# A change to a kernel

A Trainium2 kernel in raw Bass. Each change is traced through the code before it is run; then its result is given, and at the end why.

## The inputs

From the reference program:

~~~python
D_MODEL = 1024
BATCH = 1
SEQ = 256
DEPTH = 1
GDN_HEADS = 8
GDN_HEAD_DIM = 128
GDN_WIDTH = GDN_HEADS * GDN_HEAD_DIM
SSD_HEADS = 16
SSD_HEAD_DIM = 64
SSD_WIDTH = SSD_HEADS * SSD_HEAD_DIM
SSD_GROUPS = 2
SSD_STATE = 128
BC_WIDTH = SSD_GROUPS * SSD_STATE
MIX_WIDTH = GDN_WIDTH + SSD_WIDTH
CONV_K = 7
CHUNK = 64
N_EXPERTS = 16
EXPERT_FF = 512
EC_FACTOR = 2
EPS = 1e-6
DT_MIN = 1e-3
DT_MAX = 0.1
CONV_CH = 3 * GDN_WIDTH + SSD_WIDTH + 2 * BC_WIDTH
GATE_CH = GDN_WIDTH + SSD_WIDTH
SCALAR_CH = 4 * GDN_HEADS + 2 * SSD_HEADS
PROJ_OUT = CONV_CH + GATE_CH + SCALAR_CH
F32 = jnp.float32
DEPTH_2 = 2
BLOCK = 128
NEG = -1e30
MLA_HEADS = 8
MLA_Q_RANK = 256
MLA_KV_RANK = 128
MLA_NOPE = 64
MLA_ROPE = 32
MLA_V = 64
MLA_WIDTH = MLA_HEADS * MLA_V
ROPE_THETA = 10000.0
SWA_HEADS = 8
SWA_KV_HEADS = 2
SWA_GROUP = SWA_HEADS // SWA_KV_HEADS
SWA_HEAD_DIM = 64
SWA_WINDOW = 128
SWA_WIDTH = SWA_HEADS * SWA_HEAD_DIM
SWA_KV_WIDTH = SWA_KV_HEADS * SWA_HEAD_DIM
N_BRANCH = 3
def setup_inputs(seed=0):
    out = dict(first_inputs(seed))
    for name, value in second_inputs(seed + 1).items():
        if name != "x":
            out[name + "_2"] = value
    return out
def setup_inputs(seed=0):
    import zlib
    import numpy as np
    out = dict(_drawn_inputs(seed))
    spreads = {}
    factors = {'conv_b': 3.408,
     'gdn_norm_w': 4.728,
     'ssd_D': 5.606,
     'ssd_norm_w': 3.967,
     'norm2_w': 3.921,
     'b_ada_2': 2.773,
     'g_q_2': 8.0,
     'g_kv_2': 3.103,
     'sink_2': 28.578,
     'lam_k1_2': 8.0,
     'lam_k2_2': 19.842,
     'lam_q2_2': 2.817,
     'g_sub_2': 3.165}
    for name, (base, spread) in spreads.items():
        noise = np.random.default_rng([zlib.crc32(name.encode()), seed]).standard_normal(out[name].shape)
        drawn = base * np.exp(spread * noise) if base else spread * noise
        out[name] = __import__('jax').numpy.asarray(drawn.astype(out[name].dtype))
    for name, factor in factors.items():
        out[name] = (out[name] * factor).astype(out[name].dtype)
    return out
~~~

## The kernel

This version passes the check below. Parts that the changes do not touch are left out, as marked.

~~~python
import math
from contextlib import ExitStack
import concourse.bass as bass
from concourse import mybir
import numpy as np
P = 128
F32 = mybir.dt.float32
F32R = mybir.dt.float32r
ALU = mybir.AluOpType
ACT = mybir.ActivationFunctionType
AX_X = mybir.AxisListType.X
EPS = 1e-6
T = 256
TT = T // P
D = 1024
DK = D // P
GH, GD = 8, 128
SH, SP_ = 16, 64
SG = 2
# ... lines 20 to 30 left out
NE, CAP, FF = 16, 32, 512
EG = P // CAP
L2 = 2
HM, NOPE, ROPE, VM = 8, 64, 32, 64
QK_M = NOPE + ROPE
HS, KVS, DS = 8, 2, 64
HD, DD = 4, 64
# ... lines 38 to 43 left out
BIAS_W = 3 * P
# ... lines 45 to 64 left out
MODS = 3 * DK
V_GSUB = V_BADA + L2 * MODS
V_C = V_GSUB + L2
class Steps:
    def __init__(self, sem, names):
        self.sem, self.names, self.n = sem, names.split(), 0
    def at(self, name, r=0):
        return r * len(self.names) + self.names.index(name) + 1
    def one(self, name):
        due = self.names[self.n % len(self.names)]
        assert due == name, (due, name)
        self.n += 1
        return 1
# ... lines 78 to 146 left out
def hybrid_kernel(nc, A, out, scratch):
# ... lines 148 to 154 left out
    with ctx:
        def sem(name):
            return ctx.enter_context(nc.semaphore(name))
# ... lines 158 to 163 left out
        bank = [ctx.enter_context(nc.psum_tensor(f"bank{i}", [P, 512], F32)) for i in range(8)]
# ... lines 165 to 172 left out
        xres = sb("xres", TT, D)
# ... lines 174 to 176 left out
        small = sb("small", 64)
# ... lines 178 to 184 left out
        with ExitStack() as st:
# ... lines 186 to 219 left out
            xn = w_hi[0][:].rearrange("p (t d) -> p t d", t=TT)
# ... lines 221 to 254 left out
        bias = sb("bias", HS + HD, BIAS_W, where=post)
# ... lines 256 to 259 left out
        with ExitStack() as st:
# ... lines 261 to 263 left out
            hid = sb("hid", 2, FF, where=st)
            hidT = sb("hidT", 2, FF, where=st)
            routes = sb("routes", 4 * T + TT * NE + 8, where=st)
            f_norm = routes[:, 0:D]
# ... lines 268 to 290 left out
        with ExitStack() as st:
            y = sb("y", TT, D, where=st)
            xn3 = y
# ... lines 294 to 310 left out
            gs = sb("gs", TT, D, where=st)
# ... lines 312 to 344 left out
        def parts(block):
            name, i, k0, nk, c0, n = block
# ... lines 347 to 355 left out
        hi_done, lo_done = Steps(sem("hi_done"), "piece"), Steps(sem("lo_done"), "piece")
# ... lines 357 to 377 left out
        front_pe = Steps(sem("front_pe"), "cols x0 x1 x2 x3 scal cs rows")
        front_act = Steps(sem("front_act"), "rms n0 n1 n2 n3 n4 n5 n6 n7 beta lnd eg ed")
        front_dve = Steps(sem("front_dve"), "cols xn0 xn1 g gc halves rows done")
        masks_in = sem("masks_in")
        margins, front_sz, front_sl = sem("margins"), sem("front_sz"), sem("front_sl")
        conv_pe = Steps(sem("conv_pe"), "pair")
# ... lines 384 to 391 left out
        norm_sq = Steps(sem("norm_sq"), "pair")
        norm_pe = Steps(sem("norm_pe"), "pair")
        norm_act = Steps(sem("norm_act"), "pair")
        norm_dve = Steps(sem("norm_dve"), "pair")
        nat_pe = Steps(sem("nat_pe"), "bank")
        nat_out = Steps(sem("nat_out"), "bank")
        NAT = [(vnat, VT0, t, q) for t in range(TT) for q in range(2)] \
# ... lines 399 to 425 left out
        mix_gdn, mix_ssd = Steps(sem("mix_gdn"), "pair"), Steps(sem("mix_ssd"), "mixed")
# ... lines 427 to 448 left out
        rt_dve = Steps(sem("rt_dve"), "same n3 sums max aff mask sel0 sel1 selw")
        rt_pe = Steps(sem("rt_pe"), "x0 x1 x2 x3 sums logits affT posn")
        rt_pool = Steps(sem("rt_pool"), "lo0 lo1")
        gat_pe = Steps(sem("gat_pe"), "k")
        gat_act = Steps(sem("gat_act"), "k")
        sw_pe = Steps(sem("sw_pe"), "bank")
        sw_dve = Steps(sem("sw_dve"), "bank")
        cmb_bank = [bank[i] for i in (6, 3, 7, 0)]
        ex_pe = Steps(sem("ex_pe"), "gate up hT y0 y1")
# ... lines 458 to 465 stand in the diff
        ln_pe = Steps(sem("ln_pe"), "x0 x1 x2 x3")
        xs_dve, os_dve = Steps(sem("xs_dve"), "x0 x1 x2 x3 y0 y1 y2 y3"), Steps(sem("os_dve"), "bank")
        pj_pe, pj_act = Steps(sem("pj_pe"), "job"), Steps(sem("pj_act"), "job")
        mp_act = Steps(sem("mp_act"), "rms c0 c1")
# ... lines 470 to 482 left out
        w2_dve = Steps(sem("w2_dve"), "x0 x1")
# ... lines 484 to 524 left out
        def _(sp):
            sp.dma_start(xres[:], A["x"][0].rearrange("(t p) d -> p t d", p=P)).then_inc(load_x, 16)
            sp.dma_start(eye[:], A["tri"][:, 0, :]).then_inc(load_eye, 16)
            for i, (name, at, lo, n) in enumerate(ROW_LOADS):
                sp.dma_start(rows[at % P:at % P + n, at // P, :], A[name + "_rows"][lo:lo + n, :]).then_inc(load_rows, 16)
            sp.dma_start(wscal[:], A["w_in"][0].rearrange("(k p) n -> p k n", p=P)[:, :, PROJ - SCAL:PROJ]
                         ).then_inc(load_small, 16)
            for dst, name in ((brow, "dtb"), (arow, "alog"), (drow, "ssd_D")):
                lo = 0
                for part in (A[name] if isinstance(A[name], list) else [A[name]]):
                    n = part.shape[-1]
                    sp.dma_start(dst[:, lo:lo + n], part.to_broadcast([P, n])).then_inc(load_small, 16)
                    lo += n
            for n, (name, _, _, nk, _, w) in enumerate(plan):
                if slot[n] in slot[:n]:
                    sp.wait_ge(*block_free(max(m for m in range(n) if slot[m] == slot[n])))
                if n == n1:
                    sp.wait_ge(mix_ssd.sem, 1)
                if n >= n1 and slot[n] in (RING - 1, IN_MIXED) and slot[n] not in slot[n1:n]:
                    sp.wait_ge(out_pe.sem, 4)
                if n >= n1 and slot[n] == IN_GATES and slot[n] not in slot[n1:n]:
                    sp.wait_ge(mixT_pe.sem, 8)
                if slot[n] == IN_TOKENS:
                    sp.wait_ge(rt_pe.sem, rt_pe.at("sums"))
                if n == n2 + 3:
                    sp.wait_ge(table_out, 16)
                    for q in range(P // COPIES):
                        falling = bass.AP(tensor=tables.tensor, offset=P - 1 - q * COPIES,
                                          ap=[[(HS + HD) * 2 * T - 1, COPIES], [2 * T, HS + HD], [1, BIAS_W]])
                        sp.dma_start(bias[q * COPIES:(q + 1) * COPIES], falling).then_inc(bias_in, 16)
                for i, src in enumerate(parts(plan[n])):
# ... lines 556 to 561 left out
                    sp.dma_start(dst, src).then_inc(landed[slot[n]], 16)
                if n == 0:
                    sp.dma_start(tri[:], A["tri"]).then_inc(load_tri, 16)
                if n == 1:
                    for i in range(2):
                        sp.dma_start(w_r[:, :, i * NE:(i + 1) * NE], A["w_router"][0].rearrange("(k p) e -> p k e", p=P)
                                     ).then_inc(load_router, 16)
                    for src, at, n_rows in LATE_ROW_LOADS:
# ... lines 570 to 576 stand in the diff
                sp.dma_start(out[0, t * P:(t + 1) * P, half * COLW:(half + 1) * COLW], xres[:, t, half * COLW:(half + 1) * COLW]
                             ).then_inc(stored, 16)
            sp.wait_ge(stored, 4 * 16)
        @block.tensor
        def _(pe):
            taken = [0]
            def take(name):
# ... lines 584 to 586 left out
                assert got == name, (got, name)
# ... lines 588 to 593 left out
            def block_read():
                pending.append((used, 1))
            def part_read():
                pending.append((hi_read, 1))
            part = [0]
            def take_split(name):
                n = taken[0]
# ... lines 601 to 610 stand in the diff
                if pending:
                    ins.then_inc(*pending.pop(0))
                return ins
            def mm(o, lhsT, rhs, start=True, stop=True):
                return release(nc.tensor.matmul(o, lhsT, rhs, start=start, stop=stop))
# ... lines 616 to 640 left out
            def conv_tiles(pair, w, j):
                b = pair % 4
                if pair >= 4:
                    pe.wait_ge(conv_in.sem, 2 * (pair - 4) + 2)
# ... lines 645 to 648 left out
                last.then_inc(conv_pe.sem, conv_pe.one("pair"))
# ... lines 650 to 722 left out
            def nat_bank(i):
                dst, t0, t, q = NAT[i]
# ... lines 725 to 752 left out
            pe.wait_ge(front_dve.sem, front_dve.at("done"))
# ... lines 754 to 848 left out
                    last.then_inc(p_.sem, p_.one("S"))
# ... lines 850 to 852 left out
                    pe.wait_ge(a_.sem, a_.at("S", r))
# ... lines 854 to 1027 left out
            combined = [(i, g) for g in range(NE // EG - 1) for i in range(3)] + [(3, g) for g in range(NE // EG - 1)]
            def combine(i, g):
                t, half = i // 2, i % 2
                return mm(cmb_bank[i][:], selwT[:, g, t * P:(t + 1) * P], ysb[g][:, half * 512:(half + 1) * 512],
                          g == 0, g == NE // EG - 1)
            def combine_next():
                if combined[0] == (0, 0):
                    pe.wait_ge(pre_dve.sem, pre_dve.at("f1"))
                if combined[0] == (0, NE // EG - 2):
                    pe.wait_ge(ex_dve.sem, ex_dve.at("y0", NE // EG - 2))
                    pe.wait_ge(ex_act.sem, ex_act.at("y1", NE // EG - 2))
                combine(*combined.pop(0))
            for gi in range(NE // EG):
                if gi:
                    pe.wait_ge(ex_dve.sem, ex_dve.at("h", gi - 1))
                for pair in range(2):
                    for i_block, (name, k0) in enumerate(pair_order(gi * EG + 2 * pair)):
                        o = ("w_gate", "w_up").index(name)
                        w = take(name)
                        for k in range(DK // 2):
                            if gi == pair == 0 and i_block in (0, 2):
                                pe.wait_ge(gat_act.sem, k0 + k + 1)
                            for i in range(2):
                                j = 2 * pair + i
                                e = gi * EG + j
                                last = mm(bank[o][j * CAP:(j + 1) * CAP, :], xsT[:, k0 + k, e * CAP:(e + 1) * CAP],
                                          w[i][:, k, :], k0 + k == 0, k0 + k == DK - 1)
                        block_read()
                        if gi == pair == 0 and i_block == 1:
                            gather(4)
                        if gi == NE // EG - 1:
                            combine_next()
                        if pair and k0:
                            last.then_inc(ex_pe.sem, ex_pe.one(("gate", "up")[o]))
                    if gi == 0 and pair == 0:
# ... lines 1063 to 1072 stand in the diff
                    pe.wait_ge(ex_act.sem, ex_act.at("y1", gi - 1))
                for pair in range(2):
                    for k0 in range(0, FF // P, 2):
                        w = take("w_down")
                        for half in range(2):
                            for k in range(2):
                                for i in range(2):
                                    j = 2 * pair + i
                                    at = (k0 + k) * P + j * CAP
                                    last = mm(bank[4 + half][j * CAP:(j + 1) * CAP, :], hidT[:, gi % 2, at:at + CAP],
                                              w[i][:, k, half * 512:(half + 1) * 512], k0 + k == 0, k0 + k == FF // P - 1)
# ... lines 1084 to 1094 stand in the diff
                return [v[index] for v in pair]
            every = slice(None)
            def job_bank(ahead=0):
                n = pj_pe.n + ahead
                _, j = branch_of(n)
# ... lines 1100 to 1102 left out
            def channel_job(w, n, o):
                for i in range(n // P):
                    for k in range(DK):
                        last = mm3(o[:, i * T:(i + 1) * T], at(w, every, k, slice(i * P, (i + 1) * P)), at(xs, every, k),
                                   k == 0, k == DK - 1)
                last.then_inc(pj_pe.sem, pj_pe.one("job"))
            def gate_sums(w, t, c, o):
                for k in range(DK):
                    last = mm3(o[:, c * T:(c + 1) * T], at(xs, every, k, slice(t * P, (t + 1) * P)), at(w, every, k),
# ... lines 1112 to 1115 left out
            def gate_early(c, t):
                if (c, t) == (0, 0):
                    take_split("w_in_2")
                if t == 0:
                    early[c] = next_part()
# ... lines 1121 to 1123 left out
            def normed_transposes(l, t):
                pe.wait_ge(ln_dve.sem, ln_dve.at(f"xn{t}", l))
                for i in range(2):
                    for j in range(4):
                        k = 4 * i + j
                        last = tr(q4(bank[2 * t + i], j), xn3[:, t, k * P:(k + 1) * P])
                    last.then_inc(ln_pe.sem, ln_pe.one(f"x{2 * t + i}"))
            def first_jobs(l, t, sections):
                pe.wait_ge(xs_dve.sem, xs_dve.at(f"x{2 * t}", l))
                if l:
                    pe.wait_ge(w2_dve.sem, w2_dve.at(f"x{t}", l - 1))
                for ws, (kind, lo, n, _, _) in zip(sections, proj_jobs(0)[t]):
                    o = job_bank()
                    if t == 0:
                        m = take_split("w_in_2")
                    else:
# ... lines 1140 to 1149 stand in the diff
                            part_read()
                        elif ws is sections[1] and c == 0:
                            normed_transposes(l, 1)
                    last.then_inc(pj_pe.sem, pj_pe.one("job"))
            for l in range(L2):
# ... lines 1155 to 1159 left out
                for b in range(3):
# ... lines 1161 to 1164 left out
                    for section in proj_jobs(b)[1:] if b else []:
                        m = take_split("w_in_2")
                        if section[0][0] == "T" and m > 1:
                            for _, _, n, _, _ in section:
                                o = job_bank()
                                channel_job(next_part(), n, o)
# ... lines 1171 to 1233 left out
                            last.then_inc(tq_pe.sem, tq_pe.one("bank"))
# ... lines 1235 to 1307 left out
                        last.then_inc(ot_pe.sem, ot_pe.one("bank"))
# ... lines 1309 to 1325 left out
                        last.then_inc(ot_pe.sem, ot_pe.one("bank"))
# ... lines 1327 to 1331 left out
                    ws = []
# ... lines 1333 to 1352 left out
                        last.then_inc(yt_pe.sem, yt_pe.one("bank"))
                pe.wait_ge(gt_act.sem, groups_end(3 * l + 2))
                ws = []
# ... lines 1356 to 1372 left out
        def _(act):
            n_chain = [0]
            def link(ins):
                n_chain[0] += 1
                ins.then_inc(act_chain, 1)
                act.wait_ge(act_chain, n_chain[0])
            def f(o, i, fn, scale=1.0, bias=0.0, **kw):
                return nc.scalar.activation(o, i, fn, scale=scale, bias=bias, **kw)
            def warm(fn):
                f(small[:, 20:21], one32[:], fn)
            def rms(ssq, r, n):
                return f(r, ssq, ACT.Sqrt, scale=1.0 / n, bias=EPS)
# ... lines 1385 to 1387 left out
            rms(small[:, 0:2], small[:, 2:4], D).then_inc(front_act.sem, front_act.one("rms"))
# ... lines 1389 to 1427 left out
            for n in range(CT):
# ... lines 1429 to 1436 left out
                f(acc[:, i, :], raw[:, i, 0:T], ACT.Identity, scale=cols[:, V_CW + n:V_CW + n + 1],
                  bias=cols[:, V_CB + n:V_CB + n + 1]).then_inc(conv_tap0.sem, 1)
                if n in conv_mine(True):
                    if conv_mine(True).index(n):
                        act.wait_ge(conv_pool.sem, conv_mine(True).index(n))
# ... lines 1442 to 1458 left out
            def nat_copy(i):
                dst, t0, t, q = NAT[i]
# ... lines 1461 to 1465 left out
                f(o, v, ACT.Copy).then_inc(nat_out.sem, 1)
            gate_tile_out(0, 0)
            act.wait_ge(front_dve.sem, front_dve.at("done"))
            for h in range(GH):
# ... lines 1470 to 1472 left out
                for c in range(TT):
                    for d in range(2):
                        i = 2 * c + d
                        last = f(E[h % 4][:, i, :], bank[DECAY[h % 4]][:, i * P:(i + 1) * P], ACT.Exp,
                                 bias=nbias[:, c, d * GH + h:d * GH + h + 1])
# ... lines 1478 to 1493 left out
            def delta_squares(r):
                for s in range(2):
                    h = 2 * r + s
                    act.wait_ge(gdn_dve[s].sem, gdn_dve[s].at("o", r))
                    for t in range(TT):
                        last = f(cT[:, h, t * P:(t + 1) * P], onat[:, t, h * GD:(h + 1) * GD], ACT.Square,
                                 accum_out=small[:, 8 + t * GH + h:9 + t * GH + h])
                return last
            for r in range(GH // 2):
# ... lines 1503 to 1507 left out
                def rows_out(n):
                    act.wait_ge(ada_pe.sem, ada_pe.at("rows", n))
                    f(ntmp[:, n % 2, :], bank[6][:], ACT.Copy).then_inc(ada_act.sem, ada_act.one("rows"))
# ... lines 1511 to 1514 left out
                for s, h, p_, d_, a_, o_ in each():
                    act.wait_ge(p_.sem, p_.at("X5", r))
                    f(X[s], bank[1 + 3 * s][:].rearrange("p (i n) -> p i n", i=4), ACT.Copy).then_inc(a_.sem, a_.one("X5"))
                rows_out(n2_)
                for s, h, p_, d_, a_, o_ in each():
                    act.wait_ge(p_.sem, p_.at("Y6", r))
                    f(Y[s], bank[2 + 3 * s][:].rearrange("p (i n) -> p i n", i=4), ACT.Copy).then_inc(a_.sem, a_.one("Y6"))
# ... lines 1522 to 1526 left out
                    act.wait_ge(p_.sem, p_.at("S", r))
                    f(LT[:, h, 2:4, :], bank[3 * s][:, 0:2 * P].rearrange("p (i n) -> p i n", i=2), ACT.Copy
                      ).then_inc(a_.sem, a_.one("S"))
                for s, h, p_, d_, a_, o_ in each():
                    act.wait_ge(p_.sem, p_.at("Q2", r))
                    for i, (c, d) in enumerate(((1, 0), (0, 1))):
                        last = f(QS[s][:, c, :], bank[6 + s][:, i * P:(i + 1) * P], ACT.Copy,
                                 scale=eg[:, c, d * GH + h:d * GH + h + 1])
# ... lines 1535 to 1545 left out
            def state_copy(v):
                act.wait_ge(ssds_pe.sem, ssds_pe.at("h", v))
                f(hst[v % 2], bank[3][:], ACT.Copy).then_inc(ssds_act.sem, 1)
            ssd_exps(0)
            act.wait_ge(ssdh_pe.sem, 1)
            f(cbs.rearrange("p g n -> p (g n)"), bank[0][:], ACT.Copy).then_inc(ssdh_act.sem, ssdh_act.one("cb"))
# ... lines 1552 to 1555 left out
            def mix_copy(i):
# ... lines 1557 to 1560 left out
                if i < 4:
                    last = f(mixT_hi[0][:, 2 * i:2 * i + 2, :], b[:].rearrange("p (a n) -> p a n", a=2), ACT.Copy,
                             scale=cols[:, V_GDN:V_GDN + 1])
# ... lines 1564 to 1568 left out
            def out_high(q):
# ... lines 1570 to 1572 left out
                f(hi, raw_, ACT.Copy).then_inc(wo_hi.sem, wo_hi.one("piece"))
# ... lines 1574 to 1581 left out
            def state_squares(gi):
                act.wait_ge(mix_gated, gi + 1)
                n = MIX // 2 // SG
                for c in range(TT):
                    last = f(sq_out[:, c, gi * n:(gi + 1) * n], ynat[:, c, gi * n:(gi + 1) * n], ACT.Square,
                             accum_out=small[:, 24 + c * SG + gi:25 + c * SG + gi])
# ... lines 1588 to 1598 left out
            def token_squares(q):
                half, t = q // 2, q % 2
                act.wait_ge(out_dve.sem, q + 1)
                return f(xn2[:, t, half * COLW:(half + 1) * COLW], xres[:, t, half * COLW:(half + 1) * COLW], ACT.Square,
                         scale=1.0 / math.sqrt(D), accum_out=small[:, q:q + 1])
# ... lines 1604 to 1617 left out
            def high_part(t):
                f(xn2[:, t, :], xres[:, t, :], ACT.Copy, scale=small[:, 6 + t:7 + t])
                f(xn2_hi[:, t, :], xres[:, t, :], ACT.Copy, scale=small[:, 6 + t:7 + t]).then_inc(rt_act.sem, rt_act.one(f"hi{t}"))
            act.wait_ge(rt_dve.sem, rt_dve.at("max"))
            for t in range(TT):
                last = f(aff[:, t, :], aff[:, t, :], ACT.Exp, scale=small[:, 6 + t:7 + t], accum_out=stat[:, 2 + t:3 + t])
# ... lines 1624 to 1626 left out
            for k in range(DK):
                act.wait_ge(gat_pe.sem, k + 1)
                f(xsT[:, k, :], bank[4 + k % 4][:], ACT.Copy, scale=n2_rows[:, k:k + 1]).then_inc(gat_act.sem, 1)
            act.wait_ge(pre_dve.sem, pre_dve.at("lam"))
            f(lsum[:], lsum[:], ACT.Exp).then_inc(pre_act.sem, pre_act.one("lam"))
            for gi in range(NE // EG):
                act.wait_ge(ex_pe.sem, ex_pe.at("gate", gi))
                if gi >= 2:
                    act.wait_ge(ex_pe.sem, ex_pe.at("hT", gi - 2))
                f(hid[:, gi % 2, :], bank[0][:], ACT.Silu).then_inc(ex_act.sem, ex_act.one("silu"))
                act.wait_ge(ex_pe.sem, ex_pe.at("hT", gi))
                f(hidT[:, gi % 2, :], bank[2][:], ACT.Copy).then_inc(ex_act.sem, ex_act.one("hT"))
# ... lines 1639 to 1648 stand in the diff
                for dst, lo, hi, fn, s in job[4]:
# ... lines 1650 to 1661 stand in the diff
                    act.wait_ge(ln_pe.sem, ln_pe.at(f"x{2 * t + i}", l))
                    for j in range(4):
                        k = 4 * i + j
                        last = f(xT[:, k, t * P:(t + 1) * P], bank[2 * t + i][:, j * P:(j + 1) * P], ACT.Identity,
                                 scale=s_col[:, l, k:k + 1], bias=modc[:, l * MODS + k:l * MODS + k + 1])
                    last.then_inc(ln_act.sem, ln_act.one(f"n{2 * t + i}"))
            def latent_squares(t):
                act.wait_ge(pj_act.sem, pj_act.n)
# ... lines 1670 to 1681 stand in the diff
                    n_b = 3 * l + b
                    if n_b >= 2:
                        act.wait_ge(to_dve.sem, to_dve.at("o", 2 * (n_b - 2) + 1))
                    if b == 0:
# ... lines 1686 to 1691 left out
                        rms(stat3[:, 0:2], stat3[:, 4:6], RQ)
                        rms(stat3[:, 2:4], stat3[:, 6:8], RKV).then_inc(mp_act.sem, mp_act.one("rms"))
# ... lines 1694 to 1702 left out
                    if b == 0:
# ... lines 1704 to 1716 left out
                        for i in range(8):
                            act.wait_ge(tq_pe.sem, 8 * l + i + 1)
                            dst = qmT if i < 4 else kmT
                            f(dst[0:QK_M, 2 * (i % 4):2 * (i % 4) + 2, :], bank[i % 2][0:QK_M, :].rearrange("p (a n) -> p a n", a=2),
                              ACT.Copy).then_inc(tq_act.sem, tq_act.one("bank"))
                        if n_b:
                            act.wait_ge(bo_dve.sem, 4 * n_b)
                        for t in range(TT):
                            act.wait_ge(gt_pe.sem, groups(n_b) + t + 1)
                            f(gs[:, t, 0:512], bank[2 + t][:], ACT.Tanh, scale=0.5).then_inc(gt_act.sem, gt_act.one("group"))
                    def token_extras(t):
# ... lines 1728 to 1731 left out
                        elif b == 2:
                            act.wait_ge(un_V.sem, 8 * n_b + 4 * t + 4)
                            act.wait_ge(ot_pe.sem, 2 * n_b)
                            for h in range(HD):
                                link(f(oa[:, t, h * P:(h + 1) * P], bank[4 + t][:, h * P:(h + 1) * P], ACT.Square,
                                       accum_out=rr[:, t, h:h + 1]))
                            rms(rr[:, t, 0:HD], rr[:, t, 0:HD], 2 * DD).then_inc(to_act.sem, to_act.one("t"))
                    def heads_out(i):
# ... lines 1740 to 1744 left out
                        f(o, bank[4 + i][:].rearrange("p (a n) -> p a n", a=o.shape[1]), ACT.Copy,
                          scale=g_sub[:, l:l + 1] if b == 2 else 1.0).then_inc(ot_act.sem, ot_act.one("bank"))
# ... lines 1747 to 1757 left out
                    for it in range(UNITS + 1):
                        if it < UNITS:
# ... lines 1760 to 1765 left out
                            for m in range(2):
                                src = bank[u % 2][:, m * T:(m + 1) * T] if b == 0 else prob[:, u % 2, m, :]
                                last = f(prob[:, u % 2, m, :], src, ACT.Exp, scale=SCALE_M if b == 0 else 1.0,
                                         bias=nmx[:, u % 2, m:m + 1], accum_out=ssum[:, t, 2 * i + m:2 * i + m + 1])
# ... lines 1770 to 1772 left out
                        if it >= 1:
# ... lines 1774 to 1778 left out
                            f(probT[:, u % 2, 0:w_], bank[2 + u % 2][:, 0:w_], ACT.Copy).then_inc(un_pT.sem, un_pT.one("unit"))
# ... lines 1780 to 1799 left out
                      ).then_inc(yt_act.sem, yt_act.one("bank"))
                warm(ACT.Sqrt)
                for t in range(TT):
# ... lines 1803 to 1810 left out
                    f(stat3[:, 12 + t:13 + t], stat3[:, c + 1:c + 2], ACT.Sqrt, scale=1.0 / D, bias=stat3[:, c:c + 1]
                      ).then_inc(w2_act.sem, w2_act.one(f"rms{t}"))
# ... lines 1813 to 1816 left out
        def _(dve):
            n_chain = [0]
            def link(ins):
                n_chain[0] += 1
                ins.then_inc(dve_chain, 1)
                dve.wait_ge(dve_chain, n_chain[0])
            def split_lo(h, most=99):
                for q in range(lo_done.n, min(2 * h + 2, 2 * len(parts_of), lo_done.n + most)):
                    raw_, lo, hi = piece(q)
                    dve.wait_ge(hi_done.sem, q + 1)
                    tt(lo, raw_, hi.bitcast(F32), ALU.subtract).then_inc(lo_done.sem, lo_done.one("piece"))
            def split(x, hi, lo, done, step):
                link(nc.vector.tensor_copy(hi, x))
                tt(lo, x, hi.bitcast(F32), ALU.subtract).then_inc(done.sem, done.one(step))
            def inverse(v):
                link(nc.vector.reciprocal(v, v))
            tt, ts, stt = nc.vector.tensor_tensor, nc.vector.tensor_scalar, nc.vector.scalar_tensor_tensor
            nc.vector.memset(raw[:], 0.0).then_inc(margins, 1)
            nc.vector.memset(one32[:], 1.0 / 32).then_inc(c_ready, 1)
            dve.wait_ge(front_act.sem, front_act.at("rms"))
# ... lines 1837 to 1841 left out
            for t in range(TT):
                ts(xn[:, t, :], xres[:, t, :], small[:, 2 + t:3 + t], None, ALU.mult
                   ).then_inc(front_dve.sem, front_dve.one(f"xn{t}"))
# ... lines 1845 to 1849 left out
            tt(sz[:, :, 0:NSC], scal[:, :, 2 * GH:SCAL], brow[:].unsqueeze(1).to_broadcast(both), ALU.add).then_inc(front_sz, 1)
# ... lines 1851 to 1866 left out
            def decay_factors():
# ... lines 1868 to 1878 left out
                ts(neg_eg[:], eg[:], -1.0, None, ALU.mult).then_inc(front_dve.sem, front_dve.one("done"))
# ... lines 1880 to 1960 left out
            for r in range(GH // 2):
# ... lines 1962 to 2001 left out
                for s, h, p_, d_, a_, o_ in each():
                    dve.wait_ge(p_.sem, p_.at("o", r))
                    dve.wait_ge(a_.sem, a_.at("Q2", r))
                    tt(onat[:, :, h * GD:(h + 1) * GD], bank[3 * s][:, 0:2 * P].rearrange("p (c n) -> p c n", c=TT),
                       QS[s][:], ALU.add).then_inc(d_.sem, d_.one("o"))
# ... lines 2007 to 2013 left out
            def ssd_sum(u):
                dve.wait_ge(ssd_exp.sem, u + 1)
                tt(EE[u % 2][:, 0], EE[u % 2][:, 0], EE[u % 2][:, 1], ALU.add).then_inc(ssd_sum_dve.sem, ssd_sum_dve.one("unit"))
            def delta_gates(i):
# ... lines 2018 to 2023 left out
                last.then_inc(mix_gdn.sem, mix_gdn.one("pair"))
# ... lines 2025 to 2036 left out
                last.then_inc(mixT_dve.sem, mixT_dve.one("bank"))
# ... lines 2038 to 2110 left out
            for q in range(4):
# ... lines 2112 to 2114 left out
                tt(v, v, out_bank[q][:], ALU.add).then_inc(out_dve.sem, out_dve.one("q"))
# ... lines 2116 to 2141 left out
            tt(seqs[0:NE, :], seqs[0:NE, :], work[0:NE, :], ALU.mult).then_inc(rt_dve.sem, rt_dve.one("mask"))
# ... lines 2143 to 2157 left out
            nc.vector.tensor_reduce(lsum[:].rearrange("p a l -> p (a l)"), lam[:, 0:2].rearrange("p a l n -> p (a l) n"),
                                    AX_X, ALU.add).then_inc(pre_dve.sem, pre_dve.one("lam"))
# ... lines 2160 to 2162 left out
            for l in range(L2):
                ts(nlam[:, l:l + 1], nlam[:, l:l + 1], -LAM_INIT[l], None, ALU.add)
                ts(g_sub[:, l:l + 1], cols[:, V_GSUB + l:V_GSUB + l + 1], 1.0 - LAM_INIT[l], None, ALU.mult)
                gate = modc[:, l * MODS + 2 * DK:(l + 1) * MODS]
                tt(gate, gate, cols[:, V_GPOST + l * DK:V_GPOST + (l + 1) * DK], ALU.mult)
                last = stt(out=s_col[:, l], in0=modc[:, l * MODS + DK:l * MODS + 2 * DK], scalar=1.0,
                           in1=cols[:, V_GPRE + l * DK:V_GPRE + (l + 1) * DK], op0=ALU.add, op1=ALU.mult)
# ... lines 2170 to 2174 left out
            for gi in range(NE // EG):
                dve.wait_ge(ex_pe.sem, ex_pe.at("up", gi))
                dve.wait_ge(ex_act.sem, ex_act.at("silu", gi))
                v = hid[:, gi % 2, :]
                tt(v, v, bank[1][:], ALU.mult).then_inc(ex_dve.sem, ex_dve.one("h"))
                if gi == 2:
                    for i, name in enumerate(("g0", "g1", "g2", "g3", "f0", "f1")):
                        l, half = i // 2, i % 2
                        dve.wait_ge(pre_pe.sem, pre_pe.at(name))
                        v = (g_post[:, l] if l < L2 else f_norm)[:, half * 512:(half + 1) * 512]
# ... lines 2185 to 2207 stand in the diff
                    c = [v.unsqueeze(2).to_broadcast(shape) for v in c]
                n = 256 if len(shape) == 4 else 32
                w = [tmp[:, i // 2, (i % 2) * 256:(i % 2) * 256 + n] for i in range(4)]
                w = [v.rearrange("p (t h n) -> p t h n", t=TT, n=16) if len(shape) == 4 else v.rearrange("p (t n) -> p t n", t=TT)
                     for v in w]
                tt(w[0], x1, c[0], ALU.mult)
                tt(w[1], x2, c[1], ALU.mult)
                tt(w[2], x2, c[0], ALU.mult)
                link(tt(w[3], x1, c[1], ALU.mult))
                tt(o1, w[0], w[1], ALU.subtract)
                link(tt(o2, w[2], w[3], ALU.add))
# ... lines 2219 to 2238 stand in the diff
                for b in range(3):
                    n_b = 3 * l + b
                    if b == 0:
                        split_lo(read + 4)
                        dve.wait_ge(mp_act.sem, mp_act.at("rms", l))
                        inverse(stat3[:, 4:8])
                        rotate(cqkv[:, :, 384:400], cqkv[:, :, 400:416], [P, TT, 16], krt[:, :, 0:16], krt[:, :, 16:32])
                        for t in range(TT):
                            for i, (lo, n) in enumerate(((0, RQ), (RQ, RKV))):
                                last = ts(cqkv[:, t, lo:lo + n], cqkv[:, t, lo:lo + n], stat3[:, 4 + 2 * i + t:5 + 2 * i + t], None,
# ... lines 2249 to 2251 left out
                        split_lo(read + 1)
# ... lines 2253 to 2256 left out
                        x1, x2 = qv[:, :, :, NOPE:NOPE + 16], qv[:, :, :, NOPE + 16:QK_M]
                        rotate(x1, x2, [P, TT, HM, 16], x1, x2)
# ... lines 2259 to 2303 left out
                    def token_out(t):
# ... lines 2305 to 2316 left out
                        else:
# ... lines 2318 to 2320 left out
                            nc.vector.reciprocal(rr[:, t, :], ssum[:, t, :]).then_inc(to_dve.sem, to_dve.one("ss"))
# ... lines 2322 to 2350 left out
                        ins.then_inc(os_dve.sem, os_dve.one("bank"))
# ... lines 2352 to 2391 left out
                for t in range(TT):
                    for half in range(2):
                        dve.wait_ge(w2_act.sem, w2_act.at(("half", "rms")[half] + str(t), l))
# ... lines 2395 to 2398 left out
                    for half in range(2):
                        cols_ = slice(half * 512, (half + 1) * 512)
# ... lines 2401 to 2404 left out
                        elif half:
                            last.then_inc(w2_dve.sem, w2_dve.one(f"x{t}"))
# ... lines 2407 to 2418 left out
            def link(ins):
                n_chain[0] += 1
                ins.then_inc(pool_chain, 1)
                pool.wait_ge(pool_chain, n_chain[0])
# ... lines 2423 to 2568 left out
~~~

## The check

Each version is built for the chip and then run in the instruction-level simulator with its race detector on. The run must end, and the outputs must be finite and agree with the reference within bounds. A version can fail by a data race, a semaphore race, a deadlock, NaN or inf, wrong values, a read of memory that it has not written, or a refusal by the build. The simulator fills memory that was never written with NaN and refuses most reads of bytes that still belong to an earlier tile.

## Change 1, to the kernel above

~~~diff
--- before.py
+++ after.py
@@ -458,8 +458,8 @@
         ex_act = Steps(sem("ex_act"), "silu hT y1")
         ex_dve = Steps(sem("ex_dve"), "h y0")
         cmb_pe = Steps(sem("cmb_pe"), "q")
-        cmb_dve = Steps(sem("cmb_dve"), "h0 h1 done0 done1")
-        cmb_act = Steps(sem("cmb_act"), "t0 t1")
+        cmb_dve = Steps(sem("cmb_dve"), "x00 y00 x01 y01 x10 e0 x11 y10 y11 e1 root")
+        cmb_act = Steps(sem("cmb_act"), "mean0 mean1 root")
         ln_act = Steps(sem("ln_act"), "n0 n1 n2 n3")
         ln_rms = Steps(sem("ln_rms"), "t0 t1")
         ln_dve = Steps(sem("ln_dve"), "xn0 xn1")
@@ -570,7 +570,7 @@
                         sp.dma_start(rows[at - V_GPOST:at - V_GPOST + n_rows, 4, :], src).then_inc(load_late_rows, 16)
                     sp.dma_start(slots[:], A["slots"]).then_inc(load_router, 16)
                     sp.dma_start(n2_rows[:], A["norm2_w"][0].rearrange("(p k) -> p k", p=P)).then_inc(load_router, 16)
-            sp.wait_ge(cmb_dve.sem, cmb_dve.at("done1"))
+            sp.wait_ge(cmb_dve.sem, cmb_dve.at("root"))
             for i in range(4):
                 t, half = i // 2, i % 2
                 sp.wait_ge(x_done, i + 1)
@@ -601,10 +601,10 @@
                 taken[0] += 1
                 assert plan[n][0] == name and parts_of[part[0]][:2] == (n, 0), (plan[n], name)
                 return parts_of[part[0]][2]
-            def next_part():
+            def next_part(pieces=2):
                 h = part[0]
                 part[0] += 1
-                pe.wait_ge(lo_done.sem, 2 * h + 2)
+                pe.wait_ge(lo_done.sem, 2 * h + pieces)
                 _, lo, hi = part_views(h)
                 return [hi, lo]
             def release(ins):
@@ -1063,10 +1063,14 @@
                         select_weights()
                 if gi == 2:
                     norm_rows()
+                if gi == NE // EG - 1:
+                    combine_next()
                 pe.wait_ge(ex_dve.sem, ex_dve.at("h", gi))
                 for j in range(4):
                     last = tr(q4(bank[2], j), hid[:, gi % 2, j::FF // P])
                 last.then_inc(ex_pe.sem, ex_pe.one("hT"))
+                if gi == NE // EG - 1:
+                    combine_next()
                 pe.wait_ge(ex_act.sem, ex_act.at("hT", gi))
                 if gi:
                     pe.wait_ge(ex_dve.sem, ex_dve.at("y0", gi - 1))
@@ -1084,11 +1088,11 @@
                             if pair and k0:
                                 last.then_inc(ex_pe.sem, ex_pe.one(f"y{half}"))
                         block_read()
-                        if gi == NE // EG - 1:
+                        if gi == NE // EG - 1 and (len(combined) > 1 or pair and k0):
                             combine_next()
-            pe.wait_ge(ex_dve.sem, ex_dve.at("y0", 3))
-            pe.wait_ge(ex_act.sem, ex_act.at("y1", 3))
+            assert not combined
             for i in range(4):
+                pe.wait_ge(*((ex_dve.sem, ex_dve.at("y0", 3)) if i % 2 == 0 else (ex_act.sem, ex_act.at("y1", 3))))
                 combine(i, NE // EG - 1).then_inc(cmb_pe.sem, 1)
             xs, os_ = [xT_hi[:], xT_r[:]], [oT_hi[:], oT_r[:]]
             def at(pair, *index):
@@ -1140,10 +1144,12 @@
                         m = len(ws)
                     for c in range(m):
                         if t == 0:
-                            ws.append(next_part())
+                            ws.append(next_part(1 if part[0] == 0 else 2))
                         for k in range(DK):
                             if ws is sections[0] and c == 0 and k == DK // 2:
                                 pe.wait_ge(xs_dve.sem, xs_dve.at(f"x{2 * t + 1}", l))
+                                if l == t == 0:
+                                    pe.wait_ge(lo_done.sem, 2)
                             last = mm3(o[:, c * n // m:(c + 1) * n // m], at(xs, every, k, slice(t * P, (t + 1) * P)), at(ws[c], every, k),
                                        k == 0, k == DK - 1)
                         if t:
@@ -1639,10 +1645,16 @@
                 act.wait_ge(ex_pe.sem, ex_pe.at("y1", gi))
                 f(ysb[gi][:, 512:1024], bank[5][:], ACT.Copy).then_inc(ex_act.sem, ex_act.one("y1"))
             warm(ACT.Sqrt)
-            def combine_squares(t):
-                act.wait_ge(cmb_dve.sem, cmb_dve.at(f"h{t}"))
-                link(f(hid[:].rearrange("p a n -> p (a n)"), xres[:, t, :], ACT.Square, accum_out=small[:, 8 + t:9 + t]))
-                rms(small[:, 8 + t:9 + t], small[:, 10 + t:11 + t], D).then_inc(cmb_act.sem, cmb_act.one(f"t{t}"))
+            def combine_square(name, t, half):
+                act.wait_ge(cmb_dve.sem, cmb_dve.at(f"{name}{t}{half}"))
+                c = 8 + 4 * t + 2 * "xy".index(name) + half
+                return f((hid, hidT)["xy".index(name)][:, half, :], (xres, gs)["xy".index(name)][:, t, half * 512:(half + 1) * 512], ACT.Square,
+                         scale=1.0 / math.sqrt(D), accum_out=small[:, c:c + 1])
+            def combine_root(t):
+                link(combine_square("y", t, 1))
+                act.wait_ge(cmb_dve.sem, cmb_dve.at(f"e{t}"))
+                f(small[:, 2 + t:3 + t], small[:, 11 + 4 * t:12 + 4 * t], ACT.Sqrt, bias=small[:, 18 + t:19 + t]
+                  ).then_inc(ln_rms.sem, ln_rms.one(f"t{t}"))
             def do_job(job):
                 act.wait_ge(pj_pe.sem, pj_act.n + 1)
                 o = bank_of(pj_act.n)
@@ -1650,12 +1662,8 @@
                     last = f(dst, o[:, lo:hi], fn, scale=s)
                 last.then_inc(pj_act.sem, pj_act.one("job"))
             def ln_squares(l, t):
-                if l == 0:
-                    act.wait_ge(cmb_dve.sem, cmb_dve.at(f"done{t}"))
-                else:
-                    act.wait_ge(w2_dve.sem, w2_dve.at(f"x{t}", l - 1))
-                link(f(hid[:].rearrange("p a n -> p (a n)") if l == t == 0 else xn3[:, t, :], xres[:, t, :], ACT.Square,
-                       accum_out=small[:, t:t + 1]))
+                act.wait_ge(w2_dve.sem, w2_dve.at(f"x{t}", l - 1))
+                link(f(xn3[:, t, :], xres[:, t, :], ACT.Square, accum_out=small[:, t:t + 1]))
                 rms(small[:, t:t + 1], small[:, 2 + t:3 + t], D).then_inc(ln_rms.sem, ln_rms.one(f"t{t}"))
             def ln_copies(l, t):
                 for i in range(2):
@@ -1670,12 +1678,20 @@
                 for i, (lo, n) in enumerate(((0, RQ), (RQ, RKV))):
                     last = f(tmp[:, 0, 0:n], cqkv[:, t, lo:lo + n], ACT.Square, accum_out=stat3[:, 2 * i + t:2 * i + t + 1])
                     link(last)
-            combine_squares(0)
-            ln_squares(0, 0)
-            combine_squares(1)
+            combine_square("x", 0, 0)
+            combine_square("y", 0, 0)
+            combine_square("x", 0, 1).then_inc(cmb_act.sem, cmb_act.one("mean0"))
+            combine_root(0)
+            combine_square("x", 1, 0)
+            combine_square("x", 1, 1)
             ln_copies(0, 0)
-            ln_squares(0, 1)
+            combine_square("y", 1, 0).then_inc(cmb_act.sem, cmb_act.one("mean1"))
+            combine_root(1)
+            f(small[:, 4:6], small[:, 16:18], ACT.Sqrt).then_inc(cmb_act.sem, cmb_act.one("root"))
             warm(ACT.Silu)
+            act.wait_ge(cmb_dve.sem, cmb_dve.at("root"))
+            for t in range(TT):
+                f(xres[:, t, :], gs[:, t, :], ACT.Copy, scale=small[:, 4 + t:5 + t])
             ln_copies(0, 1)
             for l in range(L2):
                 for b in range(3):
@@ -2185,23 +2201,27 @@
                         nc.vector.tensor_copy(v, bank[7 if i % 2 == 0 else 3][:]).then_inc(pre_dve.sem, pre_dve.one(name))
                 dve.wait_ge(ex_pe.sem, ex_pe.at("y0", gi))
                 nc.vector.tensor_copy(ysb[gi][:, 0:512], bank[4][:]).then_inc(ex_dve.sem, ex_dve.one("y0"))
-            def combine(i):
-                t, half = i // 2, i % 2
+            def combine(t, half):
+                i, cols_ = 2 * t + half, slice(half * 512, (half + 1) * 512)
                 dve.wait_ge(cmb_pe.sem, i + 1)
-                v = xres[:, t, half * 512:(half + 1) * 512]
-                last = tt(v, v, cmb_bank[i][:], ALU.add)
-                if half:
-                    last.then_inc(cmb_dve.sem, cmb_dve.one(f"h{t}"))
-            def final_norm(t):
-                dve.wait_ge(cmb_act.sem, cmb_act.at(f"t{t}"))
-                inverse(small[:, 10 + t:11 + t])
-                stt(out=xres[:, t, :], in0=xres[:, t, :], scalar=small[:, 10 + t:11 + t], in1=f_norm, op0=ALU.mult,
-                    op1=ALU.mult).then_inc(cmb_dve.sem, cmb_dve.one(f"done{t}"))
-            for i in range(4):
-                combine(i)
+                tt(xres[:, t, cols_], xres[:, t, cols_], cmb_bank[i][:], ALU.add).then_inc(cmb_dve.sem, cmb_dve.one(f"x{t}{half}"))
+            def weighted(t, half):
+                cols_ = slice(half * 512, (half + 1) * 512)
+                dve.wait_ge(cmb_dve.sem, cmb_dve.at(f"x{t}{half}"))
+                tt(gs[:, t, cols_], xres[:, t, cols_], f_norm[:, cols_], ALU.mult).then_inc(cmb_dve.sem, cmb_dve.one(f"y{t}{half}"))
+            def mean_term(t):
+                dve.wait_ge(cmb_act.sem, cmb_act.at(f"mean{t}"))
+                x0, x1, y0 = (small[:, 8 + 4 * t + i:9 + 4 * t + i] for i in range(3))
+                mean, term = (small[:, i + t:i + t + 1] for i in (16, 18))
+                link(stt(out=mean, in0=x0, scalar=EPS, in1=x1, op0=ALU.add, op1=ALU.add))
+                stt(out=term, in0=mean, scalar=EPS, in1=y0, op0=ALU.mult, op1=ALU.add).then_inc(cmb_dve.sem, cmb_dve.one(f"e{t}"))
             dve.wait_ge(pre_dve.sem, pre_dve.at("f1"))
-            final_norm(0)
-            split_lo(0, 1)
+            combine(0, 0)
+            weighted(0, 0)
+            combine(0, 1)
+            weighted(0, 1)
+            combine(1, 0)
+            mean_term(0)
             def rotate(x1, x2, shape, o1, o2):
                 c = [rot[:, :, i * 16:(i + 1) * 16] for i in range(2)]
                 if len(shape) == 4:
@@ -2219,20 +2239,28 @@
             def normed_tokens(l, t):
                 dve.wait_ge(ln_rms.sem, ln_rms.at(f"t{t}", l))
                 inverse(small[:, 2 + t:3 + t])
-                ts(xn3[:, t, :], xres[:, t, :], small[:, 2 + t:3 + t], None, ALU.mult).then_inc(ln_dve.sem, ln_dve.one(f"xn{t}"))
-            def split_tokens(l, t):
-                for i in range(2):
+                ts(xn3[:, t, :], (xres if l else gs)[:, t, :], small[:, 2 + t:3 + t], None, ALU.mult
+                   ).then_inc(ln_dve.sem, ln_dve.one(f"xn{t}"))
+            def split_tokens(l, t, banks=(0, 1)):
+                for i in banks:
                     dve.wait_ge(ln_act.sem, ln_act.at(f"n{2 * t + i}", l))
                     k, n = slice(4 * i, 4 * i + 4), slice(t * P, (t + 1) * P)
                     split(xT[:, k, n], xT_hi[:, k, n], xT_r[:, k, n], xs_dve, f"x{2 * t + i}")
             read = 0
             normed_tokens(0, 0)
+            combine(1, 1)
+            split_lo(0, 1)
+            split_tokens(0, 0, (0,))
             split_lo(0)
-            split_tokens(0, 0)
+            split_tokens(0, 0, (1,))
             split_lo(read + 1)
-            final_norm(1)
+            weighted(1, 0)
+            weighted(1, 1)
             split_lo(read + 2)
+            mean_term(1)
             normed_tokens(0, 1)
+            dve.wait_ge(cmb_act.sem, cmb_act.at("root"))
+            nc.vector.reciprocal(small[:, 4:6], small[:, 4:6]).then_inc(cmb_dve.sem, cmb_dve.one("root"))
             split_lo(read + 3)
             split_tokens(0, 1)
             for l in range(L2):
~~~

### Trace

1. The hunks in order.
 - Semaphores: `cmb_dve` becomes eleven names from `x00` to `root`, and `cmb_act` becomes `mean0 mean1 root`.
 - sp waits for `cmb_dve` `root` instead of `done1` before the store loop.
 - `next_part(pieces=2)` makes the `lo_done` threshold `2 * h + pieces`.
 - PE expert loop, last group: two `combine_next()` calls around the hT transposes, a condition on those in the down projection, and split y0/y1 waits before the final four combines.
 - `first_jobs`: part 0 starts on one piece, with a `lo_done` 2 wait at k == 4.
 - ACT: `combine_square`, `combine_root`, a `root` square root and the final scale of `gs` into `xres`. Scratch is `hid` and `hidT`; `small` columns 2-5 and 8-19 are used.
 - DVE: `combine(t, half)`, `weighted`, `mean_term`, a split `split_tokens`, and `normed_tokens` from `gs` when l is 0. `combine(1, 1)` now follows `normed_tokens(0, 0)`. PSUM banks concerned are `cmb_bank` = 6, 3, 7, 0.

2. Do the step names match issue order? DVE issues x00, y00, x01, y01, x10, e0, then (after xn0) x11, then y10, y11, e1, (xn1), root. That equals the list of eleven. ACT issues mean0, mean1, root. `ln_rms` receives t0, t1 from `combine_root`. No assertion of `one` fires.

3. Does the `combined` list empty? It has 9 entries for i = 0..2 with g = 0..2, then (3,0), (3,1), (3,2): 12 in all. In the last group the gate/up blocks are two projections by two k0 halves for each of two pairs, so 8 pops. The call before the `h` wait pops the ninth, (2,2). The call after the transposes pops (3,0). In the down projection block 1 sees length 2 and pops (3,1); blocks 2 and 3 see length 1 without `pair and k0`; block 4 pops (3,2). `assert not combined` holds.

4. Combine 3 writes bank 0, which is also the gate output. (3,0) is issued after `pe.wait_ge(ex_dve.sem, ex_dve.at("h", gi))`, and DVE's h waits for `silu`, which is ACT's read of bank 0. That write is ordered. The final combines wait y0 for i = 0 and y1 for i = 1, and these waits stay in force for 2 and 3, so the ysb halves read are complete.

5. Are the values right? Squares carry scale 1/sqrt(1024), so each accumulator is half of a mean. For t = 0 the columns are 8, 9 (x), 10, 11 (y); for t = 1 they are 12 to 15. `mean` (16+t) is x0 + EPS + x1, `term` (18+t) is mean·EPS + y0. The root is sqrt(y1 + term), so `gs` divided by it equals the normalised token after two norms: y / sqrt(mean(y²) + EPS·mean). The final `xres` is `gs` over sqrt(mean). The algebra closes, and `warm` writes column 20 only.

6. Are the statistics read after they land? `mean0` rides the third ACT square, and the ScalarE queue is strict FIFO; `mean_term` chains its two instructions with `link`. `combine_root` links its last square and then waits `e{t}`. The `root` square root reads 16:18 after `e1`. The reciprocal waits `cmb_act` `root`, and ACT waits `cmb_dve` `root` before the scale. These are in order.

7. Does the ACT write of `xres` meet DVE readers? `weighted(1, 1)` precedes `root` on DVE, and ACT waits for `root`. The later DVE update in the w2 stage waits for `w2_act`, issued by ACT after the copy. The placement of `gs` against `routes`, `ysb` and the rest rests on lines left out, so it supports no finding.

8. `next_part(1)` for part 0: with `lo_done` at 1, k = 0..3 run, and at k == 4 there is a wait for 2. Whether a piece is a half along k is in lines left out. The sequence split_lo(0,1), x0, split_lo(0), x1 on DVE makes no wait cycle with it.

9. Now the moved `combine(1, 1)`. Formerly DVE ran `for i in range(4): combine(i)` before anything else, so all four PSUM banks had been read before any `ln_dve` increment. Now the order is `normed_tokens(0, 0)`, whose last instruction ends in `.then_inc(ln_dve.sem, ln_dve.one(f"xn{t}"))`, and then `combine(1, 1)`. With t = 1 and half = 1, i is 3, and the read is `cmb_bank[3][:]`, which is bank[0], all 128 partitions and 512 columns.

10. Who writes bank 0 next? `normed_transposes(0, 0)` on PE does `pe.wait_ge(ln_dve.sem, ln_dve.at("xn0", 0))`, then for i = 0, j = 0..3 `tr(q4(bank[2 * t + i], j), ...)`, with 2·0 + 0 = 0. So PE's first four transposes write bank 0 once `ln_dve` is 1. That value arrives when the `ts` for xn0 completes, which is before `combine(1, 1)` has executed.

11. Could some other wait close it? The natural one is on `cmb_dve` `x11`, value 7, or anything DVE issues after it. Between the xn0 increment and `combine(1, 1)` DVE signals nothing. In PE the first later DVE signals are `xs_dve` `x0` and `lo_done`, both consumed in `first_jobs`, and x0 itself needs ACT's copies of the transposes, so it comes after the writes. Five lines at the start of the l loop are left out, but they are unchanged: a wait through `cmb_dve.at` with an old name such as `h1` would raise in `names.index`, and `x11` did not exist before. PE's own earlier combine 3 orders only PE's write against itself.

12. In time, DVE's `combine(1, 1)` waits for `cmb_pe` at 4, likely reached already, and streams 512 columns of bank 0 right after the `ts`. PE starts transposes of bank 0 as soon as the same `ts` signals. They overlap in all four quadrants. The Trainium skill's page on PSUM says a TensorE write and a VectorE read on one bank and quadrant at once is a `PSUM_COLLISION`, not arbitrated, and asks for a semaphore by bank. Even without an overlap in time, nothing orders the read before the overwrite.

13. The other banks: combine 0 to 2 use banks 6, 3 and 7, all read before xn0. Transposes for t = 1 use 2 and 3 after xn1, which follows. Only bank 0 is exposed.

14. Weighing: names, counts, algebra and SBUF ordering mostly close; piece layout and `gs` placement stay unseen. The bank 0 conflict exists on every schedule as a missing order, so the race detector should report it first, at layer 0's first transposes.

Verdict before the run: it fails with a data race (chance of passing: 5 in 100).

### Result

The version failed with a data race.

~~~text
PsumBankConflict: PSUM bank conflict (core 0): PE WRITE(bank0) and the earlier DVE READ(bank0) both use PSUM bank 0, partitions 0-31, and nothing orders them: the earlier instruction is DVE instruction #489 and engine PE is only synchronized with DVE instructions through #488.
Prior Instruction I-9556 : DVE TensorTensor wait:S[cmb_pe]>=4 out=[dt.float32@xres_set+1536:[[2048, 128], [1, 512]]] in=[dt.float32@xres_set+1536:[[2048, 128], [1, 512]], dt.float32@bank0_set:[[512, 128], [1, 512]]] op=AluOpType.add  update:S[cmb_dve]++1
Current Instruction I-2570 :  PE Matmult wait:S[ln_dve]>=1 out=[dt.float32@bank0_set:[[512, 128], [1, 128]]] in=[dt.float32@eye_set:[[128, 128], [1, 128]], dt.float32@y_set:[[2048, 128], [1, 128]]] start_tensor_calc=True stop_tensor_calc=True is_transpose=True tile_size=(128, 128) tile_position=(0, 0) 
~~~

## Trying a fix

Steps 9 and 10 found it: DVE #489, the add waiting `cmb_pe` 4, is `combine(1, 1)`; #488 is the `ts` raising `ln_dve` to 1 for PE's bank 0 transpose. Reading first puts the add under that signal, needing no new wait.

~~~diff
--- before.py
+++ after.py
@@ -2248,6 +2248,6 @@
                     split(xT[:, k, n], xT_hi[:, k, n], xT_r[:, k, n], xs_dve, f"x{2 * t + i}")
             read = 0
+            combine(1, 1)
             normed_tokens(0, 0)
-            combine(1, 1)
             split_lo(0, 1)
             split_tokens(0, 0, (0,))
~~~

The bank 0 read now precedes the `xn0` increment on the same engine, so PE's wait covers it. `x11` still follows `e0`, so the names keep their order. The add waits only for `cmb_pe` 4, which PE reaches before any transpose, so no cycle arises. The remaining risk is a hidden fault in the scratch `hidT`, the placement of `gs`, or the piece layout behind `next_part(1)`. Chance of passing: 83 in 100.

The patched version passed the check.

The run confirms that the read placed ahead of `xn0` closes the race; the patched version was not run on a chip. The patch cures the fault and gives up only issuing `xn0` before the fourth add. The forecast's "before any transpose" is too wide: the hT transposes precede `cmb_pe` 4; the normed ones follow it. Its remaining risks about `gs`, `hidT` and `next_part(1)` did not show in this check.

## Why change 1 failed

The rule comes from the Trainium skill's PSUM page: a TensorE write and a VectorE read of one bank and quadrant need a semaphore between them, since the hardware does not arbitrate. Before the change, `for i in range(4): combine(i)` stood ahead of `normed_tokens(0, 0)`, so `xn0` covered all four reads. A chip would probably be harmed (not run): both accesses follow the same `ts`, so a collision or overwritten sums are likely.

The trace in hindsight. Step 9 found the moved read and step 10 the unguarded writer; step 11 rejected other waits. The message bears out steps 9 and 10.

Step 3's eight gate/up pops rest on `pair_order`, which is left out; step 7's `gs` placement and step 8's piece layout also rest on unseen lines. The patched version keeps these parts and passed, which settles them for this check only. Step 4 ordered PE's early write of bank 0 correctly, and that write still stands in the patched version. No second fault showed.

To carry over. When a PSUM access is moved later on its engine past an increment, find each access on another engine that only that increment ordered after it, and check whether it uses the same bank and quadrant.
